# A change to a kernel

A Trainium2 kernel in raw Bass. Each change is traced through the code before it is run; then its result is given, and at the end why.

## The inputs

From the reference program:

~~~python
D_MODEL = 1024
BATCH = 1
SEQ = 512
DEPTH = 2
DEC_BATCH = 8
DEC_SEQ = 16
PAST_LEN = 512
CHUNK = 64
WINDOW = 128
N_WIN_CHUNKS = WINDOW // CHUNK
HEAD_DIM = 64
HEADS_A = 8
KV_HEADS_A = 2
GROUP = HEADS_A // KV_HEADS_A
SWA_SCALE = HEAD_DIM ** -0.5
HEADS_B = 8
Q_LORA = 384
KV_LORA = 128
NOPE_DIM = 64
ROPE_DIM = 32
V_DIM = 64
MLA_SCALE = (NOPE_DIM + ROPE_DIM) ** -0.5
ROPE_THETA = 10000.0
Q_BLOCK = 128
IN_SPLITS = (HEADS_A * HEAD_DIM, KV_HEADS_A * HEAD_DIM, KV_HEADS_A * HEAD_DIM, Q_LORA, KV_LORA, ROPE_DIM)
IN_W = sum(IN_SPLITS)
NUM_BUCKETS = 32
MAX_DIST = 128
D_FF = 2816
CONV_W = 3
ALPHA = (2 * DEPTH) ** 0.25
BETA = (8 * DEPTH) ** -0.25
LN_EPS = 1e-5
RMS_EPS = 1e-6
kernel_name = 'hybrid_swa_mla_convglu_stream_step'
f32 = jnp.float32
_drawn_inputs = setup_inputs
def setup_inputs(seed: int = 0) -> dict:
    key = jax.random.key(seed)
    ks = iter(jax.random.split(key, 32))
    def nrm(shape, scale):
        return jax.random.normal(next(ks), shape, f32) * scale
    L = DEPTH
    return {
        'x_prompt': nrm((BATCH, SEQ, D_MODEL), 1.0),
        'x_sample': nrm((DEC_BATCH, DEC_SEQ, D_MODEL), 1.0),
        'cache_swa_k': nrm((L, DEC_BATCH, WINDOW, KV_HEADS_A, HEAD_DIM), 1.0),
        'cache_swa_v': nrm((L, DEC_BATCH, WINDOW, KV_HEADS_A, HEAD_DIM), 1.0),
        'cache_mla_ckv': nrm((L, DEC_BATCH, PAST_LEN, KV_LORA), 1.0),
        'cache_mla_krope': nrm((L, DEC_BATCH, PAST_LEN, ROPE_DIM), 1.0),
        'state_conv': nrm((L, DEC_BATCH, CONV_W - 1, D_FF), 1.0),
        'rel_bias': nrm((NUM_BUCKETS, HEADS_A), 0.5),
        'w_in': nrm((L, D_MODEL, IN_W), D_MODEL ** -0.5),
        'attn_sinks': nrm((L, HEADS_A), 1.0),
        'q_norm': 1.0 + nrm((L, Q_LORA), 0.02),
        'w_uq': nrm((L, Q_LORA, HEADS_B, NOPE_DIM + ROPE_DIM), Q_LORA ** -0.5),
        'kv_norm': 1.0 + nrm((L, KV_LORA), 0.02),
        'w_uk': nrm((L, KV_LORA, HEADS_B, NOPE_DIM), KV_LORA ** -0.5),
        'w_uv': nrm((L, KV_LORA, HEADS_B, V_DIM), KV_LORA ** -0.5),
        'w_proj_a': nrm((L, HEADS_A * HEAD_DIM, D_MODEL), (HEADS_A * HEAD_DIM) ** -0.5),
        'w_proj_b': nrm((L, HEADS_B * V_DIM, D_MODEL), (HEADS_B * V_DIM) ** -0.5),
        'w_gate': nrm((L, D_MODEL, 2 * D_MODEL), D_MODEL ** -0.5),
        'b_gate': nrm((L, 2 * D_MODEL), 0.02),
        'w_out': nrm((L, D_MODEL, D_MODEL), D_MODEL ** -0.5 * BETA),
        'ln1_g': 1.0 + nrm((L, D_MODEL), 0.02),
        'ln1_b': nrm((L, D_MODEL), 0.02),
        'w_up': nrm((L, D_MODEL, 2 * D_FF), D_MODEL ** -0.5),
        'conv_w': nrm((L, CONV_W, D_FF), CONV_W ** -0.5),
        'conv_b': nrm((L, D_FF), 0.02),
        'w_down': nrm((L, D_FF, D_MODEL), D_FF ** -0.5 * BETA),
        'ln2_g': 1.0 + nrm((L, D_MODEL), 0.02),
        'ln2_b': nrm((L, D_MODEL), 0.02),
    }
def setup_inputs(seed=0):
    import zlib
    import numpy as np
    out = dict(_drawn_inputs(seed))
    spreads = {}
    factors = {'cache_mla_ckv': 2.826,
     'cache_mla_krope': 5.388,
     'rel_bias': 3.221,
     'attn_sinks': 8.0,
     'q_norm': 8.0,
     'kv_norm': 2.977,
     'b_gate': 8.0,
     'conv_b': 8.0}
    for name, (base, spread) in spreads.items():
        noise = np.random.default_rng([zlib.crc32(name.encode()), seed]).standard_normal(out[name].shape)
        drawn = base * np.exp(spread * noise) if base else spread * noise
        out[name] = __import__('jax').numpy.asarray(drawn.astype(out[name].dtype))
    for name, factor in factors.items():
        out[name] = (out[name] * factor).astype(out[name].dtype)
    return out
~~~

## The kernel

This version passes the check below. Parts that the changes do not touch are left out, as marked.

~~~python
from contextlib import ExitStack
import numpy as np
import concourse.bass as bass
from concourse import mybir
F32 = mybir.dt.float32
F32R = mybir.dt.float32r
ALU = mybir.AluOpType
ACT = mybir.ActivationFunctionType
AX = mybir.AxisListType.X
P = 128
DEPTH, D, SEQ, NREQ, TDEC, PAST, CHUNK, WINDOW = 2, 1024, 512, 8, 16, 512, 64, 128
# ... lines 12 to 17 stand in the diff
QL, KVL, ROPE, NOPE, VD = 384, 128, 32, 64, 64
KQ = QL // P
DFF, CW = 2816, 3
NF = DFF // P
F1, F2 = 12, 10
BUCKETS = 32
ALPHA = (2 * DEPTH) ** 0.25
SWA_SCALE = HD ** -0.5
MLA_SCALE = (NOPE + ROPE) ** -0.5
LN_EPS, RMS_EPS = 1e-5, 1e-6
NEG = -(2.0 ** 100)
NB = SEQ // P
# ... lines 30 to 36 left out
SLAB_W = (Z_W + UQ_W + [2048] * KD + [2048] * 4 + [2048] * 4 + [2048] * F1 + [F1 * P] * KD + [2048] * F2 + [F2 * P] * KD)
# ... lines 38 to 43 left out
S_DN1 = S_UP1 + F1
# ... lines 45 to 56 left out
J_DN1 = J_UP1 + 2 * F1
# ... lines 58 to 64 left out
USERS = ([(0, 1), (2, 3), (4, 4), (5, 6), (9, 10), (J_KA, J_VA), (J_NOPE + 3,) * 2, (J_ROPE[3],) * 2]
         + [None] * KD + [(J_PROJ + 4 * k + 1, J_PROJ + 4 * k + 3) for k in range(4)]
         + [(before_norm(J_OUT, 2 * k), before_norm(J_OUT, 2 * k + 1)) for k in range(4)]
         + [(J_UP1 + 2 * k, J_UP1 + 2 * k + 1) for k in range(F1)] + [(J_DN1 + k,) * 2 for k in range(KD)]
# ... lines 69 to 99 left out
def build(nc, inp, out):
    ctx = ExitStack()
    with ctx:
        def sb(name, shape, dt=F32):
            return ctx.enter_context(nc.sbuf_tensor(name, shape, dt))
        x_hi = sb("x_hi", [P, KD, T], F32R)
        x_lo = sb("x_lo", [P, KD, T], F32R)
        w_raw = sb("w_raw", [P, 2, 2048])
        w_hi = sb("w_hi", [P, 2, 2048], F32R)
        w_lo = sb("w_lo", [P, 2, 2048], F32R)
# ... lines 110 to 127 left out
        def place(name, at, shape, dt=F32):
            size = int(np.prod(shape[1:]))
            used[0] = max(used[0], at + size)
            with ExitStack() as s:
                if at:
                    s.enter_context(nc.sbuf_tensor("below_" + name, [P, at], F32))
                return s.enter_context(nc.sbuf_tensor(name, shape, dt))
# ... lines 135 to 189 left out
        h_lo = place("h_lo", KD * T, [P, KD, T], F32R)
        ya_hi = place("ya_hi", 16 * T, [P, 4, T], F32R)
        ya_lo = place("ya_lo", 20 * T, [P, 4, T], F32R)
        yb_hi = place("yb_hi", 24 * T, [P, 4, T], F32R)
        yb_lo = place("yb_lo", 28 * T, [P, 4, T], F32R)
        gates = place("gates", 32 * T, [P, 3, 2, T])
        mix_a = place("mix_a", 38 * T, [P, T])
        mix_b = place("mix_b", 39 * T, [P, T])
        x_in = place("x_in", 16 * T, [P, KD, T])
        res = place("res", 16 * T, [P, KD, T])
        mean = place("mean", 34 * T, [P, T])
        sum_d = place("sum_d", 35 * T, [P, T])
# ... lines 202 to 215 stand in the diff
        ctx.enter_context(nc.sbuf_tensor("arena", [P, used[0]], F32))
        ps = ctx.enter_context(nc.psum_tensor("ps", [P, 8, 512], F32))
        def sem(name):
            return ctx.enter_context(nc.semaphore(name))
        raw_loaded = [sem("raw_loaded0"), sem("raw_loaded1")]
        raw_free, whi_ready, wlo_ready = sem("raw_free"), sem("whi_ready"), sem("wlo_ready")
        low_made = sem("low_made")
        job_done, job_taken = sem("job_done"), sem("job_taken")
        table_loaded, consts_loaded = sem("table_loaded"), sem("consts_loaded")
        x_loaded = [sem("x_loaded%d" % k) for k in range(4)]
        table_done, table_stored, bias_loaded = sem("table_done"), sem("table_stored"), sem("bias_loaded")
        bias_tab, bias_masked = sem("bias_tab"), sem("bias_masked")
        par_loaded = sem("par_loaded")
        sinks_ready = sem("sinks_ready")
        sq_ready, rms_std, cq_scaled, cq_hi_ready, cq_lo_ready = (
            sem("sq_ready"), sem("rms_std"), sem("cq_scaled"), sem("cq_hi_ready"), sem("cq_lo_ready"))
        ckv_ready, kr_ready = sem("ckv_ready"), sem("kr_ready")
        qr_ready, qrs_ready, exp_table = sem("qr_ready"), sem("qrs_ready"), sem("exp_table")
        bs_loaded = sem("bs_loaded")
        mask_made, rows_loaded = sem("mask_made"), sem("rows_loaded")
        rotated_loaded = [sem("rotated_loaded0"), sem("rotated_loaded1")]
        kn_even, kn_odd, v_b_ready = sem("kn_even"), sem("kn_odd"), sem("v_b_ready")
        scores_done, peak_ready, exp_ready, probs_ready = (
            sem("scores_done"), sem("peak_ready"), sem("exp_ready"), sem("probs_ready"))
        turned, turned_act, turned_dve, out_done, out_taken = (
            sem("turned"), sem("turned_act"), sem("turned_dve"), sem("out_done"), sem("out_taken"))
        yb_hi_ready, ya_hi_ready, ya_lo_ready = sem("yb_hi_ready"), sem("ya_hi_ready"), sem("ya_lo_ready")
        yb_lo_ready = sem("yb_lo_ready")
        gates_ready, mixed, h_hi_ready, h_lo_ready = sem("gates_ready"), sem("mixed"), sem("h_hi_ready"), sem("h_lo_ready")
        gate_done, gate_taken = sem("gate_done"), sem("gate_taken")
        gate_stored = [sem("gate_stored%d" % k) for k in range(2)]
        gate_loaded = [sem("gate_loaded%d" % k) for k in range(3)]
        res_ready, first_ready, shift_ready, shifted, sq_made = (
            sem("res_ready"), sem("first_ready"), sem("shift_ready"), sem("shifted"), sem("sq_made"))
        added_d, added_sq, first_half_done = sem("added_d"), sem("added_sq"), sem("first_half_done")
        def by_half(name):
            return [sem(name + "0"), sem(name + "1")]
        shifted_h, sq_made_h, added_d_h, added_sq_h = (
            by_half("shifted_h"), by_half("sq_made_h"), by_half("added_d_h"), by_half("added_sq_h"))
        mean_ready, mean_sq, var_ready, ln_std = (
            by_half("mean_ready"), by_half("mean_sq"), by_half("var_ready"), by_half("ln_std"))
        centred, ln_scaled, xn_hi, xn_lo = by_half("centred"), by_half("ln_scaled"), by_half("xn_hi"), by_half("xn_lo")
        ext_ready, conv_ready, gelu_ready, fh_ready, fh_hi_ready, fh_lo_ready = (
# ... lines 259 to 264 stand in the diff
        dve_chain = sem("dve_chain")
        N_STORE = 5
        KF = KD - 2
        N_PAR = 11
        N_ROWS = 3
        gate_dram = nc.dram_tensor("gate_logits", (2 * KD, P, T), F32).ap()
        mask_dram = nc.dram_tensor("mask_rows", (2, NB, SEQ), F32).ap()
        table_dram = nc.dram_tensor("bias_table", (P * (PITCH + 1),), F32).ap()
        def cols(a):
            return slice(a * HT, (a + 1) * HT)
        def halves(ap):
            return ap.rearrange("p (a n) -> p a n", a=2)
        def pair(n, parts=slice(0, P)):
            k = 2 * (n % 4)
# ... lines 279 to 284 stand in the diff
            eng.sem_inc(settled, 1)
        def turned_copy(u, half):
            kind, i, g = UNITS[u]
            b, bank = u % 2, 4 + half
            if kind == "Ap":
                nk = 1 if i == 0 else 2
                to = probs_t[:, b, :].rearrange("p (k g t q) -> p g t k q", k=2, g=GROUPS, t=2)[:, half, :, 0:nk, :]
                return to, ps[:, bank, :].rearrange("p (t k q) -> p t k q", t=2, k=2)[:, :, 0:nk, :]
            if kind == "As":
                rows = slice(0, TDEC) if half else slice(0, P)
                return probs_t[rows, b, half * P:half * P + P], ps[rows, bank, 0:P]
            if kind == "Bp":
                nk = i + 1
                to = probs_t[:, b, :].rearrange("p (k h q) -> p k h q", k=4, h=2)[:, 0:nk, half, :]
                return to, ps[:, bank, 0:nk * P].rearrange("p (k q) -> p k q", q=P)
            if half:
                return probs_t[64:64 + TDEC, b, PAST:PAST + P], ps[0:TDEC, bank, 0:P]
            return probs_t[:, b, 0:PAST], ps[:, bank, 0:PAST]
        def row(t, j):
            if isinstance(j, int):
                return t[:, j, :]
            return t[:, bass.ds(j, 1), :].rearrange("p a n -> p (a n)")
# ... lines 307 to 312 left out
        def _(sp):
# ... lines 314 to 322 left out
            for layer in range(DEPTH):
                def load_slab(s, slab=None, first=None):
                    sp.wait_ge(raw_free, layer * NS + (s if slab is None else slab) + 1)
                    settle(sp)
                    w = SLAB_W[s % NS]
                    at_ = (s if slab is None else slab) + (4 if s >= S_OUT else 0)
# ... lines 329 to 354 left out
                def load_loop(s0, n, per):
                    settle(sp)
                    with sp.Fori(0, n) as i:
                        for k in range(per):
                            load_slab(s0 + k, s0 + k + i * per)
# ... lines 360 to 416 left out
                sp.wait_ge(job_taken, layer * NJ + J_VA + 2)
# ... lines 418 to 433 left out
                sp.wait_ge(job_taken, layer * NJ + J_ROPE[3] + 2)
# ... lines 435 to 442 left out
                def load_cache(r):
# ... lines 444 to 448 left out
                    row = lambda name: inp[name][bass.ds(layer * NREQ + r, 1)].rearrange("a p n -> p (a n)")
                    sp.dma_start(ckvc[:, r % 2, :], row("ckvc")).then_inc(bs_loaded, 16)
                    sp.dma_start(ckvc_t[:], row("ckvc_t")).then_inc(bs_loaded, 16)
                    sp.dma_start(krc_t[ROPE:2 * ROPE, :], row("krc_t")).then_inc(bs_loaded, 16)
# ... lines 453 to 488 left out
            for a in range(2):
                for k in range(KD):
                    sp.wait_ge(y_ready, a * KD + k + 1)
                    sp.dma_start(out["y_t"][:, k, cols(a)], res[:, k, cols(a)]).then_inc(y_stored, 16)
# ... lines 493 to 496 left out
        def _(pool):
# ... lines 498 to 503 left out
            def low(s, slab, layer=0, made=0):
                for half in range(2):
# ... lines 506 to 512 left out
                    pool.tensor_tensor(w_lo[:, s % 2, c], w_raw[:, s % 2, c],
                                       w_hi[:, s % 2, c].bitcast(F32), ALU.subtract).then_inc(wlo_ready, 1)
# ... lines 515 to 538 left out
        def _(act):
# ... lines 540 to 545 left out
            for a in range(2):
                for k in range(KD):
                    act.wait_ge(x_loaded[2 * a + k // 4], 16)
                    A(x_hi[:, k, cols(a)], x_in[:, k, cols(a)], ACT.Copy).then_inc(xn_hi[a], 1)
                    if a == 0 and k in (3, 7):
                        s = k // 4
                        act.wait_ge(raw_loaded[s], 16)
                        for half in range(2):
                            c = half_slab(s, half)
                            A(w_hi[:, s, c], w_raw[:, s, c], ACT.Copy).then_inc(whi_ready, 1)
            third_high(third_z[0], 2, 32)
            for layer in range(DEPTH):
                def high(s, i=0, per=0, jper=0, halves_=(0, 1)):
                    slab = s + i * per
                    for half in halves_:
# ... lines 561 to 563 left out
                        else:
                            act.wait_ge(job_done, layer * NJ + (JC + USERS[s - 2][half] + 1) + i * jper)
                        c = half_slab(s, half)
                        A(w_hi[:, s % 2, c], w_raw[:, s % 2, c], ACT.Copy).then_inc(whi_ready, 1)
                def job(n):
                    act.wait_ge(job_done, layer * NJ + JC + n + 1)
                def taken(n):
                    act.wait_ge(job_taken, layer * NJ + n + 2)
# ... lines 572 to 578 left out
                for k, (n, width) in enumerate(((J_SCQ, QL), (J_SCKV, KVL))):
                    job(n)
                    A(halves(rms[:, k, :]), pair(n), ACT.Sqrt, bias=RMS_EPS, scale=1.0 / width).then_inc(rms_std, 1)
# ... lines 582 to 585 left out
                for k in range(4):
                    job(J_KN + k)
                    A(kb[0:NOPE, 2 * k, :], ps[0:NOPE, 2 * ((J_KN + k) % 4), :], ACT.Copy).then_inc(kn_even, 1)
                for k in range(NB):
                    job(J_V + k)
                    A(v_b[:, k, :], ps[:, 2 * ((J_V + k) % 4), :], ACT.Copy).then_inc(v_b_ready, 1)
# ... lines 592 to 661 left out
                for k in range(4):
                    act.wait_ge(job_taken, layer * NJ + J_UV + 2)
# ... lines 664 to 676 left out
                def shift(job0):
                    act.wait_ge(job_done, layer * NJ + JC + job0 + J_SHIFT + 1)
                    A(halves(mean[:]), pair(job0 + J_SHIFT), ACT.Copy, scale=-1.0 / P).then_inc(shift_ready, 1)
                def square(which, k):
# ... lines 681 to 684 left out
                    A(sq[:, k % 2, :], res[:, k, :], ACT.Square).then_inc(sq_made, 1)
                def square_half(which, a, k):
# ... lines 687 to 689 left out
                    A(sq[:, k % 2, cols(a)], res[:, k, cols(a)], ACT.Square).then_inc(sq_made_h[a], 1)
                def moments(which, job0, a):
# ... lines 692 to 695 left out
                    else:
                        act.wait_ge(job_done, layer * NJ + JC + job0 + J_SUM + 1)
# ... lines 698 to 742 left out
                def feed(j, k, jj, job0, n_first, ahead):
                    act.wait_ge(job_done, layer * NJ + JC + n_first + 2 * jj + 1)
# ... lines 745 to 761 left out
                    A(row(hf_hi, jj), f_h[:], ACT.Copy).then_inc(fh_hi_ready, 1)
# ... lines 763 to 796 left out
        def _(dve):
# ... lines 798 to 805 left out
            TT, TSC, STT = dve.tensor_tensor, dve.tensor_scalar, dve.scalar_tensor_tensor
            dve.sem_inc(job_taken, 1)
# ... lines 808 to 812 left out
            dve.tensor_copy(tab_sb[:], ps[0:HEADS, 0, 0:REL]).then_inc(bias_tab, 1)
# ... lines 814 to 818 left out
            def weights_low(to, high, s, half, count):
                c = half_slab(s, half)
                dve.wait_ge(whi_ready, count)
                TT(to[:, c], w_raw[:, s % 2, c], high[:, c].bitcast(F32), ALU.subtract).then_inc(low_made, 1)
# ... lines 823 to 826 left out
            for layer in range(DEPTH):
                restart()
                def job(n):
                    dve.wait_ge(job_done, layer * NJ + JC + n + 1)
                def take(n, to, src=None):
                    job(n)
                    dve.tensor_copy(to, pair(n) if src is None else src).then_inc(job_taken, 1)
# ... lines 834 to 839 left out
                TT(halves(kr_t[:, 1, :]), pair(J_KR, slice(32, 64)), halves(sin_t[32:64, :]), ALU.mult
                   ).then_inc(job_taken, 1)
                dve.wait_ge(job_taken, layer * NJ + J_KR + 2)
                TT(kr_r, kr_t[:, 0, :], kr_t[:, 1, :], ALU.add).then_inc(kr_ready, 1)
                TSC(nsink_p[:], sink_p[:], -1.0, None, ALU.mult).then_inc(sinks_ready, 1)
                TSC(nsink_s[:], sink_s[:], -1.0, None, ALU.mult).then_inc(sinks_ready, 1)
                def take_queries(n, to, streams):
# ... lines 847 to 851 left out
                    dve.tensor_copy(streams, src.rearrange("p (c r t) -> p c r t", c=streams.shape[1], t=TDEC)
                                    ).then_inc(job_taken, 1)
# ... lines 854 to 857 left out
                for k, n in enumerate((J_SCQ, J_SCKV)):
                    dve.wait_ge(rms_std, layer * 2 + k + 1)
                    link(dve.reciprocal(rms[:, k, :], rms[:, k, :]))
                    dve.sem_inc(job_taken, 1)
# ... lines 862 to 866 left out
                for k in range(KQ):
                    dve.wait_ge(cq_hi_ready, layer * KQ + k + 1)
                    TT(cq_lo[:, k, :], cqz[:, k, :], cq_hi[:, k, :].bitcast(F32), ALU.subtract).then_inc(cq_lo_ready, 1)
# ... lines 870 to 875 left out
                for k in range(4):
                    job(J_KN + k)
                    dve.tensor_copy(kb[0:NOPE, 2 * k + 1, :], ps[NOPE:P, 2 * ((J_KN + k) % 4), :]).then_inc(kn_odd, 1)
                    dve.wait_ge(kn_even, layer * 4 + k + 1)
                    dve.wait_ge(kn_odd, layer * 4 + k + 1)
                    dve.sem_inc(job_taken, 1)
                for k in range(NB):
                    dve.wait_ge(v_b_ready, layer * NB + k + 1)
                    dve.sem_inc(job_taken, 1)
                take(J_VN, v_new.rearrange("p a n -> p (a n)"), flat(2 * (J_VN % 4), 1024, slice(0, TDEC)))
                take(J_CN, ckv_new.rearrange("p a n -> p (a n)"), flat(2 * (J_CN % 4), 1024, slice(0, TDEC)))
                for k in range(4):
# ... lines 888 to 893 left out
                    dve.tensor_copy(q_nope[:, k, :], src[:, 1, SEQ - HT:]).then_inc(job_taken, 1)
                for k in range(2):
                    n0, n1 = J_ROPE[2 * k:2 * k + 2]
                    job(n0)
                    TT(halves(cqz[:, 0, :]), pair(n0), halves(cos_t[:]), ALU.mult).then_inc(job_taken, 1)
                    job(n1)
                    TT(halves(cqz[:, 1, :]), pair(n1), halves(sin_t[:]), ALU.mult).then_inc(job_taken, 1)
                    dve.wait_ge(job_taken, layer * NJ + n1 + 2)
                    TT(q_r[k][:], cqz[:, 0, :], cqz[:, 1, :], ALU.add).then_inc(qr_ready, 1)
                    dve.wait_ge(qr_ready, layer * 2 + k + 1)
                    if k == 0:
# ... lines 905 to 909 left out
                        ins.then_inc(job_taken, 1)
# ... lines 911 to 914 left out
                def peaks(u):
# ... lines 916 to 918 left out
                    if kind == "Ap":
# ... lines 920 to 926 left out
                        link(STT(two(st_nm[:, b, :]), two(st_mx[:, b, :]), -1.0, heads(nsink_p[:]), ALU.mult, ALU.min))
                        TT(two(st_d[:, b, :]), two(st_nm[:, b, :]), heads(sink_p[:]), ALU.add).then_inc(peak_ready, 1)
                    elif kind == "As":
                        sc = ps[:, 2 * b, 0:SKEYS]
                        link(STT(sc, sc, SWA_SCALE, bias_s[:], ALU.mult, ALU.add))
                        link(dve.tensor_reduce(st_mx[:, b, 0:1], sc, AX, ALU.max))
                        link(STT(st_nm[:, b, 0:1], st_mx[:, b, 0:1], -1.0, nsink_s[:], ALU.mult, ALU.min))
                        TT(st_d[:, b, 0:1], st_nm[:, b, 0:1], sink_s[:], ALU.add).then_inc(peak_ready, 1)
                    else:
                        if kind == "Bp":
                            m = 2
                            link(dve.tensor_reduce(st_mx[:, b, 0:2], ps[:, 2 * b:2 * b + 2, 0:(i + 1) * P], AX, ALU.max))
# ... lines 939 to 941 left out
                        TSC(st_nm[:, b, 0:m], st_mx[:, b, 0:m], -MLA_SCALE, None, ALU.mult).then_inc(peak_ready, 1)
                def normalise(u):
# ... lines 944 to 947 left out
                    if kind[0] == "A":
                        link(TT(st_sum[:, b, 0:m], st_sum[:, b, 0:m], st_es[:, b, 0:m], ALU.add))
                    link(dve.reciprocal(st_ri[:, b, 0:m], st_sum[:, b, 0:m]))
                    n = {"Ap": P if i == 0 else WB, "As": SKEYS, "Bp": (i + 1) * P, "Bs": BKEYS}[kind]
                    for t in range(m):
                        pr = probs[:, b, t * (1024 // m):t * (1024 // m) + n]
                        ins = TSC(pr, pr, st_ri[:, b, t:t + 1], None, ALU.mult)
# ... lines 955 to 960 left out
                def take_out(u):
                    kind, i, g = UNITS[u]
                    o = ps[:, 6, :]
# ... lines 964 to 966 left out
                    elif kind == "As":
                        s0 = SEQ + i * TDEC
                        dve.tensor_copy(y_a[0:HD, :, s0:s0 + TDEC], o[0:HD, 0:HD].rearrange("p (t q) -> p t q", t=GH))
                        to, src = y_a[HD:P, :, s0:s0 + TDEC], o[HD:P, HD:P].rearrange("p (t q) -> p t q", t=GH)
# ... lines 971 to 995 left out
                for k in range(4):
                    dve.wait_ge(ya_hi_ready, layer * 4 + k + 1)
                    TT(ya_lo[:, k, :], y_a[:, k, :], ya_hi[:, k, :].bitcast(F32), ALU.subtract).then_inc(ya_lo_ready, 1)
                take(J_UV, y_b[:, :, SEQ:], ps[:, 2 * (J_UV % 4), :].rearrange("p (k n) -> p k n", k=4))
                for k in range(4):
                    dve.wait_ge(yb_hi_ready, layer * 4 + k + 1)
                    TT(yb_lo[:, k, :], y_b[:, k, :], yb_hi[:, k, :].bitcast(F32), ALU.subtract).then_inc(yb_lo_ready, 1)
                for j in range(KD):
                    for k, to in ((0, mix_a), (1, mix_b)):
                        dve.wait_ge(gates_ready, layer * (2 * KD) + 2 * j + k + 1)
                        job(J_PROJ + 2 * j + k)
                        TT(halves(to[:]), pair(J_PROJ + 2 * j + k), halves(gates[:, j % 3, k, :]), ALU.mult
                           ).then_inc(job_taken, 1)
                    dve.wait_ge(job_taken, layer * NJ + J_PROJ + 2 * j + 3)
                    TT(mix_a[:], mix_a[:], mix_b[:], ALU.add).then_inc(mixed, 1)
                    dve.wait_ge(h_hi_ready, layer * KD + j + 1)
                    TT(h_lo[:, j, :], mix_a[:], h_hi[:, j, :].bitcast(F32), ALU.subtract).then_inc(h_lo_ready, 1)
# ... lines 1013 to 1021 stand in the diff
                    base = layer * 2 + which
                    dve.wait_ge(job_taken, layer * NJ + job0 + J_SHIFT + 1)
                    dve.wait_ge(shift_ready, base + 1)
                    dve.sem_inc(job_taken, 1)
                    for k in range(2):
                        TT(res[:, k, :], res[:, k, :], mean[:], ALU.add).then_inc(shifted, 1)
                def last_sum(which, n, k):
                    job(n)
                    TT(halves(res[:, k, :]), pair(n), halves(res[:, k, :]), ALU.add).then_inc(shifted, 1)
                    dve.wait_ge(shifted, (layer * 2 + which) * KF + k + 1)
                    dve.sem_inc(job_taken, 1)
                def add_d(which, k):
# ... lines 1034 to 1038 left out
                    TT(sum_d[:], res[:, 0, :] if k == 1 else sum_d[:], res[:, k, :], ALU.add).then_inc(added_d, 1)
                def add_sq(which, k):
# ... lines 1041 to 1044 left out
                    TT(sum_sq[:], sq[:, 0, :] if k == 1 else sum_sq[:], sq[:, k % 2, :], ALU.add).then_inc(added_sq, 1)
                def add_d_half(which, a):
# ... lines 1047 to 1049 left out
                    TT(sum_d[:, cols(a)], sum_d[:, cols(a)], res[:, KF, cols(a)], ALU.add).then_inc(added_d_h[a], 1)
                def add_sq_half(which, a):
# ... lines 1052 to 1054 left out
                    TT(sum_sq[:, cols(a)], sum_sq[:, cols(a)], sq[:, 0, cols(a)], ALU.add).then_inc(added_sq_h[a], 1)
                def last_sum_half(which, n, a, k):
# ... lines 1057 to 1061 left out
                    TT(res[:, k, cols(a)], one(n, a), res[:, k, cols(a)], ALU.add).then_inc(shifted_h[a], 1)
                    if a == 1:
                        dve.wait_ge(shifted_h[1], base * 2 + k - KF + 1)
                        dve.sem_inc(job_taken, 1)
                def norm(which, job0, v_gain, v_beta, second, third):
                    base = layer * 2 + which
                    def variance(a):
# ... lines 1069 to 1073 left out
                        STT(std[:, cols(a)], one(job0 + J_SQUARES, a), 1.0 / D, sq[:, 0, cols(a)], ALU.mult, ALU.subtract
                            ).then_inc(var_ready[a], 1)
                        dve.wait_ge(mean_ready[a], base + 1)
                        if a == 1:
                            dve.sem_inc(job_taken, 1)
                            dve.wait_ge(var_ready[1], base + 1)
                            dve.sem_inc(job_taken, 1)
# ... lines 1081 to 1085 left out
                    def centre(a, k):
                        TT(res[:, k, cols(a)], res[:, k, cols(a)], mean[:, cols(a)], ALU.add).then_inc(centred[a], 1)
                    def tile(a, k):
                        dve.wait_ge(centred[a], base * KD + k + 1)
                        STT(res[:, k, cols(a)], res[:, k, cols(a)], vec[:, v_gain + k:v_gain + k + 1], std[:, cols(a)],
                            ALU.mult, ALU.mult).then_inc(ln_scaled[a], 1)
                        if k + 2 < KD:
                            centre(a, k + 2)
                    def low(a, k):
                        dve.wait_ge(xn_hi[a], base * KD + (KD + k + 1))
                        STT(x_lo[:, k, cols(a)], res[:, k, cols(a)], vec[:, v_beta + k:v_beta + k + 1],
                            x_hi[:, k, cols(a)].bitcast(F32), ALU.add, ALU.subtract).then_inc(xn_lo[a], 1)
# ... lines 1098 to 1131 left out
                for k in range(2):
                    n = before_norm(J_OUT, k)
                    job(n)
                    STT(halves(res[:, k, :]), halves(x_hi[:, k, :].bitcast(F32)), ALPHA, pair(n), ALU.mult, ALU.add
                        ).then_inc(job_taken, 1)
                    dve.wait_ge(job_taken, layer * NJ + n + 2)
# ... lines 1138 to 1160 left out
                def feed(j, jj, job0, n_first):
                    w = lambda c: vec[:, bass.ds(V_CW + c * NF + j, 1)]
                    dve.wait_ge(ext_ready, layer * NF + j + 1)
                    dve.sem_inc(job_taken, 1)
                    link(TSC(f_conv[:, 0:NC_], f_ext[:, 2:EXT], w(2), vec[:, bass.ds(V_CB + j, 1)], ALU.mult, ALU.add))
                    link(STT(f_conv[:, 0:NC_], f_ext[:, 1:EXT - 1], w(1), f_conv[:, 0:NC_], ALU.mult, ALU.add))
                    STT(f_conv[:, 0:NC_], f_ext[:, 0:EXT - 2], w(0), f_conv[:, 0:NC_], ALU.mult, ALU.add
                        ).then_inc(conv_ready, 1)
                    dve.wait_ge(job_done, layer * NJ + JC + n_first + 2 * jj + 2)
                    dve.wait_ge(gelu_ready, layer * NF + j + 1)
                    up = pair(job0 + 1)
                    TT(f_h[:, 0:HT], up[:, 0, :], f_gelu[:, 0:HT], ALU.mult)
                    TT(f_h[:, HT:SEQ], up[:, 1, 0:SEQ - HT], f_gelu[:, HT:SEQ], ALU.mult)
                    link(TT(f_h[:, SEQ:].rearrange("p (r n) -> p r n", r=NREQ),
                            up[:, 1, SEQ - HT:].rearrange("p (r n) -> p r n", r=NREQ),
                            f_gelu[:, SEQ + 2:EXT].rearrange("p (r n) -> p r n", r=NREQ)[:, :, 0:TDEC], ALU.mult))
                    dve.sem_inc(fh_ready, 1)
                    dve.sem_inc(job_taken, 1)
                    dve.wait_ge(fh_hi_ready, layer * NF + j + 1)
                    TT(row(hf_lo, jj), f_h[:], row(hf_hi, jj).bitcast(F32), ALU.subtract).then_inc(fh_lo_ready, 1)
                    dve.wait_ge(fh_lo_ready, layer * NF + j + 1)
                def feed_half(f0, nf, job0):
                    settle(dve)
                    with dve.Fori(0, nf // 2) as i:
# ... lines 1185 to 1187 left out
                feed_half(0, F1, J_UP1)
# ... lines 1189 to 1192 left out
                feed_half(F1, F2, J_UP2)
                dve.wait_ge(res_ready, layer * KD + KD)
                for k in range(2):
                    n = before_norm(J_DN2, k)
                    r = res[:, k, :]
                    job(n)
                    ins = TT(halves(r), pair(n), halves(r), ALU.add)
# ... lines 1200 to 1204 left out
                    dve.sem_inc(job_taken, 1)
                    if k == 1:
                        take_shift(1, J_DN2)
                middle(1, J_DN2, lambda k: link(TT(res[:, k, :], res[:, k, :], mean[:], ALU.add)))
# ... lines 1209 to 1216 left out
        def _(pe):
            MM = pe.matmul
            pe.sem_inc(job_done, JC)
            pe.wait_ge(table_loaded, 32)
            MM(ps[0:HEADS, 0, 0:REL], rel_sb[:], hot_sb[:], start=True, stop=True).then_inc(table_done, 1)
            pe.wait_ge(bias_tab, 1)
            for layer in range(DEPTH):
                def start_job(n, i=0, per=0):
                    if n >= 4:
                        pe.wait_ge(job_taken, layer * NJ + (n - 3 + 1) + i * per)
                    else:
                        pe.wait_ge(job_taken, layer * NJ + 1)
                def highs(s, half):
                    pe.wait_ge(whi_ready, layer * (2 * NS) + 2 * s + half + 1)
                def weights(s, half, i=0, sper=0):
                    pe.wait_ge(whi_ready, layer * (2 * NS) + (2 * s + half + 1) + i * (2 * sper))
                    pe.wait_ge(wlo_ready, layer * (2 * NS) + (2 * s + half + 1) + i * (2 * sper))
                def dense(n, s, tile0, tiles, hi, lo, part=None, i=0, jper=0, sper=0, ready=None, at=None):
                    start_job(n, i, jper)
                    if part is not None:
                        weights(s, part % 2, i, sper)
                    out_ = pair(n)
                    for t in range(tiles):
                        if part == 2 and t == tiles // 2:
                            weights(s, 1, i, sper)
                        if ready is not None:
                            ready(t)
                        c = (tile0 + t) * P
                        wh, wl = (w_hi[:, s % 2, c:c + P], w_lo[:, s % 2, c:c + P]) if at is None else (
                            at[0][:, c:c + P], at[1][:, c:c + P])
                        for x, w in ((hi, wh), (lo, wh), (hi, wl)):
# ... lines 1248 to 1253 stand in the diff
                    for a in range(2):
                        ins = MM(out_[:, a, :], lhs, rhs[:, a * HT:(a + 1) * HT], start=first, stop=last)
                    return ins
                def four(n, s, before):
                    for a in range(2):
                        if a == 1:
                            for k in range(4):
                                start_job(n + k)
                        order = [(0, 0)] + [(t + 1 - slot, slot) for t in range(KD - 1) for slot in (0, 1)] + [(KD - 1, 1)]
                        for t, slot in order:
                            pe.wait_ge(xn_hi[a], before + t + 1)
                            for j in (2 * slot, 2 * slot + 1):
                                late = a == 0 and j == 3
                                if t == 0 and a == 0:
                                    highs(s + slot, j % 2)
                                    if not late:
                                        weights(s + slot, j % 2)
                                c = (j % 2 * KD + t) * P
                                for k, w in enumerate((w_hi,) if late else (w_hi, w_lo)):
                                    MM(one(n + j, a), w[:, slot, c:c + P], x_hi[:, t, cols(a)],
                                       start=t == 0 and k == 0, stop=False)
                        if a == 0:
                            weights(s + 1, 1)
                            for t in range(KD):
                                MM(one(n + 3, a), w_lo[:, 1, (KD + t) * P:(KD + t + 1) * P], x_hi[:, t, cols(a)],
# ... lines 1279 to 1281 left out
                        for t, slot in order:
                            pe.wait_ge(xn_lo[a], before + t + 1)
                            for j in (2 * slot, 2 * slot + 1):
                                c = (j % 2 * KD + t) * P
                                ins = MM(one(n + j, a), w_hi[:, slot, c:c + P], x_lo[:, t, cols(a)],
                                         start=False, stop=t == KD - 1)
                                if t == KD - 1 and a == 1:
                                    ins.then_inc(job_done, 1)
                def z(n, s, tile0, part, at=None):
                    dense(n, s, tile0, KD, x_hi, x_lo, part, at=at)
# ... lines 1292 to 1295 left out
                for n, tiles in ((J_SCQ, range(KQ)), (J_SCKV, [KQ])):
                    start_job(n)
                    pe.wait_ge(consts_loaded, 32)
                    pe.wait_ge(sq_ready, layer * (KQ + 1) + tiles[-1] + 1)
                    for k in tiles:
                        ins = full(n, ones[:], cq_sq[:, k, :], k == tiles[0], k == tiles[-1])
                    ins.then_inc(job_done, 1)
# ... lines 1303 to 1306 left out
                for k in range(4):
                    ins = pe.transpose(ps[:, 2 * (J_WUK % 4), k * P:(k + 1) * P], ukc[:, k, :], ident[:])
                ins.then_inc(job_done, 1)
# ... lines 1310 to 1312 left out
                pe.wait_ge(job_taken, layer * NJ + J_WUK + 2)
                for k in range(4):
                    start_job(J_KN + k)
                    MM(ps[:, 2 * ((J_KN + k) % 4), :], w_uk[:, k, :], ckv_t[:, 0:SEQ], start=True, stop=True
                       ).then_inc(job_done, 1)
                for b in range(NB):
                    start_job(J_V + b)
                    MM(ps[:, 2 * ((J_V + b) % 4), :], ckv_t[:, b * P:(b + 1) * P], uv[:], start=True, stop=True
                       ).then_inc(job_done, 1)
                for n, src in ((J_VN, v_t), (J_CN, ckv_t)):
                    start_job(n)
                    for r in range(NREQ):
                        c = SEQ + r * TDEC
                        ins = pe.transpose(ps[0:TDEC, 2 * (n % 4) + r // 4, (r % 4) * P:(r % 4 + 1) * P],
                                           src[:, c:c + TDEC], ident[:])
                    ins.then_inc(job_done, 1)
                pe.wait_ge(cq_lo_ready, layer * KQ + KQ)
                for k in range(4):
                    dense(J_NOPE + k, S_UQ, KQ * k, KQ, cq_hi, cq_lo, {0: 0, 2: 1}.get(k))
                for k in range(4):
                    dense(J_ROPE[k], S_UQ + 1, KQ * k, KQ, cq_hi, cq_lo, {0: 0, 2: 1}.get(k))
                    if k == 1:
                        start_job(J_LAT)
                        pe.wait_ge(job_taken, layer * NJ + J_NOPE + 3 + 2)
                        for t in range(4):
                            for hh in range(2):
                                hp = slice(hh * NOPE, (hh + 1) * NOPE)
                                ins = MM(ps[:, 2 * (J_LAT % 4) + hh, t * TS:(t + 1) * TS], ukc[hp, t, :],
                                         q_nope[hp, t, :], start=True, stop=True)
                        ins.then_inc(job_done, 1)
# ... lines 1343 to 1346 left out
                        ins.then_inc(job_done, 1)
                def scores(u):
# ... lines 1349 to 1367 left out
                    elif kind == "As":
# ... lines 1369 to 1371 left out
                        s0 = SEQ + i * TDEC
# ... lines 1373 to 1383 left out
                    else:
                        s0 = SEQ + i * TDEC
# ... lines 1386 to 1454 left out
                def gate_half(h):
# ... lines 1456 to 1462 left out
                    for t in range(4 * q, 4 * q + 4):
                        c0 = (which * KD + t) * P
                        wh, wl = w_hi[:, j % 2, c0:c0 + P], w_lo[:, j % 2, c0:c0 + P]
                        for x, w in ((x_hi, wh), (x_lo, wh), (x_hi, wl)):
                            ins = MM(ps[:, 7, 0:HT], w, x[:, t, a * HT:(a + 1) * HT],
                                     start=t == 0 and w is wh and x is x_hi, stop=t == KD - 1 and w is wl)
                    if q == 1:
                        ins.then_inc(gate_done, 1)
                pe.wait_ge(job_taken, layer * NJ + J_ROPE[2] + 2)
# ... lines 1472 to 1474 left out
                pe.wait_ge(job_taken, layer * NJ + J_ROPE[3] + 2)
# ... lines 1476 to 1491 left out
                for h in range(HEADS):
                    hp = slice(h % 2 * VD, (h % 2 + 1) * VD)
                    ins = MM(ps[hp, 2 * (J_UV % 4), h // 2 * TS:(h // 2 + 1) * TS], uv[:, h * VD:(h + 1) * VD],
                             q_lat[:, :, h * TDEC:(h + 1) * TDEC], start=True, stop=True)
                ins.then_inc(job_done, 1)
                for j in range(KD):
                    k, half = divmod(j, 2)
                    dense(J_PROJ + 2 * j, S_PROJ + k, half * KD, 4, ya_hi, ya_lo, half,
                          ready=(lambda t: pe.wait_ge(ya_lo_ready, layer * 4 + t + 1)) if j == 0 else None)
                    dense(J_PROJ + 2 * j + 1, S_PROJ + k, half * KD + 4, 4, yb_hi, yb_lo, None,
                          ready=(lambda t: pe.wait_ge(yb_lo_ready, layer * 4 + t + 1)) if j == 0 else None)
                def sums(which, job0, k):
                    base = layer * 2 + which
                    if k == 1:
                        start_job(job0 + J_SHIFT)
                        pe.wait_ge(first_ready, base + 1)
                        full(job0 + J_SHIFT, ones[:], res[:, 0, :]).then_inc(job_done, 1)
                def half_sums(which, job0, a):
                    base = layer * 2 + which
                    for n, added, rest, made, last in (
                            (job0 + J_SUM, added_d_h[a], sum_d, shifted_h[a], res[:, KD - 1, cols(a)]),
# ... lines 1513 to 1516 left out
                        MM(one(n, a), ones[:], rest[:, cols(a)], start=True, stop=False)
                        pe.wait_ge(made, base * 2 + 2)
                        MM(one(n, a), ones[:], last, start=False, stop=True).then_inc((first_half_done, job_done)[a], 1)
                def last_jobs(which, job0, nt, hi, lo, slab, tile0, part):
                    for a, k in ((0, KF), (0, KF + 1), (1, KF), (1, KF + 1)):
                        n, s = before_norm(job0, k), slab(k)
                        if a == 0:
                            start_job(n)
                            weights(s, part(k) % 2)
                        for t in range(nt):
                            if a == 0 and part(k) == 2 and t == nt // 2:
                                weights(s, 1)
                            c = (tile0(k) + t) * P
                            wh, wl = w_hi[:, s % 2, c:c + P], w_lo[:, s % 2, c:c + P]
                            for x, w in ((hi, wh), (lo, wh), (hi, wl)):
                                ins = MM(one(n, a), w, x[:, t, cols(a)],
                                         start=t == 0 and w is wh and x is hi, stop=t == nt - 1 and w is wl)
                        ins.then_inc((first_half_done, job_done)[a], 1)
                        if a == 1:
                            half_sums(which, job0, k - KF)
                for k in range(KF):
                    dense(before_norm(J_OUT, k), S_OUT + k // 2, (k % 2) * KD, KD, h_hi, h_lo, k % 2,
                          ready=(lambda t: pe.wait_ge(h_lo_ready, layer * KD + t + 1)) if k == 0 else None)
                    sums(0, J_OUT, k)
                last_jobs(0, J_OUT, KD, h_hi, h_lo, lambda k: S_OUT + k // 2, lambda k: k % 2 * KD, lambda k: k % 2)
                def up_half(s0, job0, n):
                    settle(pe)
                    with pe.Fori(0, n) as i:
                        for k in range(2):
                            g = dict(i=i, jper=4, sper=2)
                            dense(job0 + 2 * k, s0 + k, 0, KD, x_hi, x_lo, 0, **g)
                            dense(job0 + 2 * k + 1, s0 + k, KD, KD, x_hi, x_lo, 1, **g)
                def rows(t, f0):
                    pe.wait_ge(fh_lo_ready, layer * NF + (f0 + t + 1))
                def down_half(s0, job0, nf):
# ... lines 1552 to 1559 stand in the diff
                    at = third_u if k == 0 else None
                    dense(n, s, 0, KD, x_hi, x_lo, 0, at=at)
                    dense(n + 1, s, KD, KD, x_hi, x_lo, 1, at=at)
                up_half(S_UP1 + 4, J_UP1 + 8, F1 // 2 - 2)
                down_half(S_DN1, J_DN1, F1)
                up_half(S_UP2, J_UP2, F2 // 2)
                for k in range(KF):
                    dense(before_norm(J_DN2, k), S_DN2 + k, 0, F2, hf_hi, hf_lo, 2,
                          ready=(lambda t: rows(t, F1)) if k == 0 else None)
                    sums(1, J_DN2, k)
                last_jobs(1, J_DN2, F2, hf_hi, hf_lo, lambda k: S_DN2 + k, lambda k: 0, lambda k: 2)
def tiles_of(w, cols):
    w = w[:, cols]
    return w.reshape(w.shape[0] // P, P, w.shape[1]).transpose(1, 0, 2).reshape(P, -1)
def slabs_of(w_in, w_uq, w_gate, w_proj_a, w_proj_b, w_out, w_up, w_down):
# ... lines 1575 to 1601 left out
    for f0, f1 in ((0, F1), (F1, NF)):
# ... lines 1603 to 1636 left out
def kernel(x_prompt, x_sample, cache_swa_k, cache_swa_v, cache_mla_ckv, cache_mla_krope, state_conv,
# ... lines 1638 to 1669 left out
    inp = {k[3:]: nc.dram_tensor(k, v.shape, mybir.dt.from_np(v.dtype), kind="ExternalInput").ap()
# ... lines 1671 to 1688 left out
~~~

## The check

Each version is built for the chip and then run in the instruction-level simulator with its race detector on. The run must end, and the outputs must be finite and agree with the reference within bounds. A version can fail by a data race, a semaphore race, a deadlock, NaN or inf, wrong values, a read of memory that it has not written, or a refusal by the build. The simulator fills memory that was never written with NaN and refuses most reads of bytes that still belong to an earlier tile.

## Change 1, to the kernel above

~~~diff
--- before.py
+++ after.py
@@ -12,6 +12,7 @@
 TS = NREQ * TDEC
 T = SEQ + TS
 HT = T // 2
+FT = T - 256
 KD = D // P
 HEADS, GROUPS, HD = 8, 2, 64
 GH = HEADS // GROUPS
@@ -202,14 +203,14 @@
         sum_sq = place("sum_sq", 36 * T, [P, T])
         std = place("std", 36 * T, [P, T])
         sq = place("sq", 37 * T, [P, 2, T])
-        hf_hi = place("hf_hi", 0, [P, F1, T], F32R)
+        hf = place("hf", 0, [P, 3 * F1, T], F32R)
+        hf_hi, hf_lo = hf[:, 0:F1, :], hf[:, 2 * F1:3 * F1, :]
         EXT = 2 + SEQ + NREQ * (TDEC + 2)
         NC_ = EXT - 2
         f_ext = place("f_ext", 12 * T, [P, EXT + 2])
         f_conv = place("f_conv", 12 * T + EXT + 2, [P, EXT + 2])
         f_gelu = place("f_gelu", 12 * T + 2 * (EXT + 2), [P, EXT + 2])
         assert 3 * (EXT + 2) <= 4 * T
-        hf_lo = place("hf_lo", 24 * T, [P, F1, T], F32R)
         f_h = place("f_h", 36 * T, [P, T])
         rel_sb = place("rel_sb", 0, [BUCKETS, HEADS])
         hot_sb = place("hot_sb", T, [BUCKETS, REL])
@@ -259,6 +260,7 @@
             sem("ext_ready"), sem("conv_ready"), sem("gelu_ready"), sem("fh_ready"), sem("fh_hi_ready"),
             sem("fh_lo_ready"))
         ext_clear = sem("ext_clear")
+        res_begun = sem("res_begun")
         stored, kv_stored, layer_done = sem("stored"), sem("kv_stored"), sem("layer_done")
         settled = sem("settled")
         y_ready, y_stored = sem("y_ready"), sem("y_stored")
@@ -279,6 +281,10 @@
             return ps[parts, k:k + 2, 0:HT]
         def one(n, a):
             return ps[:, 2 * (n % 4) + a, 0:HT]
+        def first_cols(n):
+            return ps[:, 2 * (n % 4), 0:FT]
+        def last_cols(n):
+            return ps[:, 2 * (n % 4) + 1, :].rearrange("p (x n) -> p x n", x=2)
         def flat(bank, n, parts=slice(0, P)):
             return ps[parts, bank:bank + 2, :].rearrange("p a n -> p (a n)")[:, 0:n]
         def settle(eng):
@@ -1013,9 +1019,11 @@
                     dve.wait_ge(h_lo_ready, layer * KD + j + 1)
                 def residual(n, k, j, n_loop):
                     dve.wait_ge(job_done, layer * NJ + JC + n_loop + j + 1)
-                    r = row(res, j)
-                    STT(halves(r), halves(row(x_hi, j).bitcast(F32)), ALPHA, pair(n + k), ALU.mult, ALU.add
-                        ).then_inc(job_taken, 1)
+                    r, x = row(res, j), row(x_hi, j).bitcast(F32)
+                    STT(r[:, 0:FT], x[:, 0:FT], ALPHA, first_cols(n + k), ALU.mult, ALU.add)
+                    STT(r[:, FT:], x[:, FT:], ALPHA, last_cols(n + k)[:, 0, :], ALU.mult, ALU.add).then_inc(res_begun, 1)
+                    dve.wait_ge(res_begun, layer * KD + j + 1)
+                    TT(r[:, FT:], last_cols(n + k)[:, 1, :], r[:, FT:], ALU.add).then_inc(job_taken, 1)
                     dve.wait_ge(job_taken, layer * NJ + n_loop + j + 2)
                     STT(r, row(x_lo, j).bitcast(F32), ALPHA, r, ALU.mult, ALU.add).then_inc(res_ready, 1)
                 def take_shift(which, job0):
@@ -1248,6 +1256,27 @@
                             for a in range(2):
                                 ins = MM(out_[:, a, :], w, x[:, t, a * HT:(a + 1) * HT],
                                          start=t == 0 and w is wh and x is hi, stop=t == tiles - 1 and w is wl)
+                    ins.then_inc(job_done, 1)
+                def joint(n, s, tiles, i, jper, sper, ready):
+                    start_job(n, i, jper)
+                    weights(s, 0, i, sper)
+                    both = hf.rearrange("p (x f) n -> p x f n", x=3)
+                    for t in range(tiles):
+                        if t == tiles // 2:
+                            weights(s, 1, i, sper)
+                        ready(t)
+                        c = t * P
+                        wh, wl = w_hi[:, s % 2, c:c + P], w_lo[:, s % 2, c:c + P]
+                        def both_last():
+                            return MM(last_cols(n), wh, both[:, 0:3:2, t, FT:], start=t == 0, stop=t == tiles - 1)
+                        if t == 0:
+                            both_last()
+                        for x, w in ((hf_hi, wh), (hf_lo, wh), (hf_hi, wl)):
+                            MM(first_cols(n), w, x[:, t, 0:FT], start=t == 0 and w is wh and x is hf_hi,
+                               stop=t == tiles - 1 and w is wl)
+                        MM(last_cols(n)[:, 0, :], wl, hf_hi[:, t, FT:], start=False, stop=False)
+                        if t:
+                            ins = both_last()
                     ins.then_inc(job_done, 1)
                 def full(n, lhs, rhs, first=True, last=True, out_=None):
                     out_ = pair(n) if out_ is None else out_
@@ -1552,8 +1581,8 @@
                     settle(pe)
                     with pe.Fori(0, 2) as i:
                         for k in range(4):
-                            dense(job0 + k, s0 + k, 0, nf, hf_hi, hf_lo, 2, i=i, jper=4, sper=4,
-                                  ready=(lambda t: rows(t, 0)) if k == 0 else None)
+                            joint(job0 + k, s0 + k, nf, i, 4, 4,
+                                  (lambda t: rows(t, 0)) if k == 0 else (lambda t: None))
                 four(J_UP1, S_UP1, layer * (2 * KD) + KD)
                 for k in range(2):
                     s, n = S_UP1 + 2 + k, J_UP1 + 4 + 2 * k
~~~

### Trace

1. The diff, hunk by hunk.
 - `FT = T - 256`: T = 512 + 128 = 640, HT = 320, FT = 384.
 - `hf_hi` and `hf_lo` become slices of one tensor `hf`, [P, 36, 640], at offset 0.
 - New semaphore `res_begun`.
 - `first_cols(n)`: bank 2(n%4), columns 0:384. `last_cols(n)`: bank 2(n%4)+1, all 512 columns viewed as [P, 2, 256].
 - `residual` on DVE: one STT over `halves` becomes STT, STT, wait, TT.
 - New `joint` on PE, using `w_hi`, `w_lo`, `hf` and both banks of job n.
 - `down_half` calls `joint` in place of `dense` for the eight J_DN1 jobs.

2. Addresses of `hf`. `hf[:, 0:F1, :]` covers words 0 to 12T, as before. `hf[:, 2 * F1:3 * F1, :]` starts at row 24, so at 24T, and ends at 36T, the place of the old `hf_lo`. `f_h` begins at 36T. `used[0]` is already at least 40T from `mix_b`, so the arena does not grow.

3. Does the middle third of `hf`, 12T to 24T, clash with `f_ext`, `f_conv`, `f_gelu` (12T to 16T) or `res` (16T to 24T)? `both = hf.rearrange("p (x f) n -> p x f n", x=3)` has strides 12T for x and T for f. `both[:, 0:3:2, t, FT:]` takes x = 0 and x = 2: rows t and 24 + t, columns 384 to 639. For t = 11 these are rows 11 and 35. No element lies in rows 12 to 23, so the DVE writes of `res` made while PE runs later down jobs touch none of the bytes named.

4. Legality of that operand. Partitions come from dim 0; the later steps are 24·640 = 15360 elements and 1, inside one partition's row of the tensor and below the 16-bit limit for a step. It streams 2·256 = 512 elements, the moving maximum. The output is 512 fp32 = 2048 bytes, exactly one bank. `first_cols` takes 384·4 = 1536 bytes of the other bank. Shapes agree: [128, 2, 256] on both sides, and [128, 384] on both sides.

5. Who writes the rows before PE reads them? ACT writes `row(hf_hi, jj)` and increments `fh_hi_ready`. DVE waits for that, writes `row(hf_lo, jj)`, and increments `fh_lo_ready`. In `joint` with k = 0, `ready(t)` is `rows(t, 0)`, waiting for `fh_lo_ready >= layer * NF + t + 1`. It stands before the t = 0 `both_last()`, which already needs the low row. t = 0 waits for 1, t = 6 for 7, t = 11 for 12 in layer 0. Jobs k = 1 to 3 have an empty `ready`, but job k = 0 precedes them on PE and has waited for all 12. The second trip repeats satisfied waits. Both names now index the same bytes as their producers use.

6. Weights. `weights(s, 0, i, sper)` comes first and `weights(s, 1, i, sper)` at t = 6. The slab is F1·P = 1536 wide, with c = 0 to 1408; half one starts at 768 = 6·128. Each new read of `w_hi` or `w_lo` is therefore behind its half's wait. `i * 8` is added for sper = 4, and the slot parity `s % 2` is unchanged by a step of four slabs. The reuse count in `USERS` is `(J_DN1 + k,) * 2`, tied to job completion, and `joint` still increments `job_done` once.

7. Accumulation in the second bank. At t = 0: `both_last()` with start=True writes all 512 columns, so columns 0:256 hold wh·hi and 256:512 hold wh·lo. Then `wl`·hi goes to columns 0:256 with start=False and adds. At t = 1 to 11, the `wl` matmul adds first, then `both_last()` adds with start=False. Does a second start clear these bits? The first bank's start is on another bank, and the Trainium skill's PSUM page limits the cleared region to the bank containing the output. At t = 11 the last instruction is `both_last()` with stop=True, covering all 512 columns.

8. Accumulation in the first bank. `x is hf_hi` compares with the same Python object placed in the tuple, so start is true only for (hf_hi, wh) at t = 0. The stop is on (hf_hi, wl) at t = 11. Three products per t are present: hi·wh, lo·wh, hi·wl. In the second bank the same three products are split over two column ranges, awaiting one sum.

9. Does `ins.then_inc(job_done, 1)` cover everything? `ins` is bound from t = 1 onward, and tiles = 12, so it is the t = 11 `both_last()`. The first bank's last matmul precedes it. The skill's TensorE page states that matmuls complete in program order, so the increment covers both banks.

10. Bank reuse. `start_job(n, i, jper)` waits for `job_taken` of job n − 4, the previous user of the two banks. In `residual`, the only `job_taken` increment is on the final TT. The two STTs have finished by then, since TT waits on `res_begun`, incremented by the second one. That the first STT is finished when the second is rests on VectorE being strict FIFO. The VectorE page's warning is about a dependent read with no semaphore. Here the first STT's result is read only two instructions later, behind two waits, and the second STT is an intervening op as well.

11. `res_begun` counting. One increment per residual, eight per layer. j = 0 in layer 0 waits for 1, j = 4 for 5, j = 7 for 8; layer 1 runs 9 to 16. The calls of `residual` are left out, but `job_done` is waited as `n_loop + j + 1` and `job_taken` as `n_loop + j + 2`, which fixes j as the job index within the group, advancing by one. Only DVE increments and waits, so no other increment can satisfy it.

12. Values in `residual`. r[0:384] = ALPHA·x + first columns. r[384:640] = ALPHA·x + wh·hi + wl·hi, then the TT adds wh·lo. The final STT adds ALPHA·`x_lo` over the whole row, after `job_taken` shows the TT complete. The old sum is restored; only rounding order differs. Each DVE instruction takes one PSUM input and one SBUF input, all outputs are SBUF fp32, and all start at partition 0.

13. Forms of indexing. `row` now applies `bass.ds` to an already sliced AP with base 24T. `inp[name][bass.ds(...)]` shows `bass.ds` slices on APs, although only with Python int starts there, and a nonzero base is not visible either. The stepped slice `0:3:2` must give two entries, as in NumPy. Inside `residual`, four dynamic start offsets replace two; register use in the builder cannot be summed from the printed lines.

14. Weighing. No data fault follows from the changed lines. The riskiest new access is the `both[:, 0:3:2, t, FT:]` read, which jumps over memory that DVE is writing; it is closed by its stride of 24T and by `rows(t, 0)` standing before it. The next is the unsemaphored first STT, closed by `dve.wait_ge(res_begun, ...)` and the `job_taken` wait. The residual risk is in the builder's handling of the stepped slice and dynamic slices. The forecast is a pass.

Verdict before the run: it passes the check (chance of passing: 87 in 100).

### Result

The version passed the check. It also gave the right result on a Trainium2 chip.

## Why change 1 passed

A near version read memory that it had not written, or went out of bounds:

~~~text
RuntimeError: Attempt to read data for sbuf tensor hf (id: 137) accessed memory that's potentially conflicting with
  - hf_hi (line 135, 
~~~

From that version to this one:

~~~diff
--- before.py
+++ after.py
@@ -204,6 +204,6 @@
         std = place("std", 36 * T, [P, T])
         sq = place("sq", 37 * T, [P, 2, T])
-        hf_hi = place("hf_hi", 0, [P, F1, T], F32R)
         hf = place("hf", 0, [P, 3 * F1, T], F32R)
+        hf_hi, hf_lo = hf[:, 0:F1, :], hf[:, 2 * F1:3 * F1, :]
         EXT = 2 + SEQ + NREQ * (TDEC + 2)
         NC_ = EXT - 2
@@ -212,5 +212,4 @@
         f_gelu = place("f_gelu", 12 * T + 2 * (EXT + 2), [P, EXT + 2])
         assert 3 * (EXT + 2) <= 4 * T
-        hf_lo = place("hf_lo", 24 * T, [P, F1, T], F32R)
         f_h = place("f_h", 36 * T, [P, T])
         rel_sb = place("rel_sb", 0, [BUCKETS, HEADS])
~~~

The easiest place to break is the new read `both[:, 0:3:2, t, FT:]`, which takes the high and low rows through one tensor, `hf`. The deciding rule comes from the check and the message: in the simulator most reads must take their bytes through the tensor that wrote them, even where another tensor has the same address.

`hf_hi, hf_lo = hf[:, 0:F1, :], hf[:, 2 * F1:3 * F1, :]` meets it. ACT's `row(hf_hi, jj)` and DVE's `row(hf_lo, jj)` write into `hf`, and `rows(t, 0)` waits for `fh_lo_ready` before the first job reads row t.

The near version placed `hf_hi` at 0 and `hf_lo` at 24T as tensors of their own, and `hf` over both. Its message names a read of `hf` against `hf_hi`: bytes written under `hf_hi`. The read is likely `both_last()`, the only printed use of `hf` there.

The addresses are equal in both versions: 0 to 12T for the high rows, 24T to 36T for the low. The view uses rows t and 24 + t, so it skips the middle third, where `res` lies. The near version on a chip: not run. This version gave the right result on one.

The trace in hindsight. Step 1 has the deciding fact, that `hf_hi` and `hf_lo` become slices of one tensor `hf`, but the trace draws no conclusion from it. Steps 3 and 5 are true of rows and bytes (0 to 11 and 24 to 35, and "Both names now index the same bytes as their producers use"), but the bytes are the same in the near version, so they do not tell the two apart. Step 2 had the equal addresses.

Step 10 is false in "read only two instructions later": after the first STT come the second STT, the TT and then the reading STT, so it is the third instruction later. The two waits stand.

Step 12 is false in "Each DVE instruction takes one PSUM input and one SBUF input": the last STT reads `x_lo` and `r`, both in SBUF. The other three fit.

Step 11 rested on left-out calls of `residual`. The result settles step 13's doubts over the stepped slice, dynamic slices and registers.

To carry over. When a change reads two buffers through one wider view, check that their writers write through that same tensor, as slices of it, and not through separate tensors placed at equal addresses; then check that the view's steps skip whatever lies between.
